# A change to a kernel

A Trainium2 kernel in raw Bass. Each change is traced through the code before it is run; then its result is given, and at the end why.

## The inputs

From the reference program:

~~~python
D_MODEL = 1024
BATCH = 1
SEQ = 512
DEPTH = 1
MLA_HEADS = 8
MLA_NOPE = 64
MLA_ROPE = 32
MLA_V = 64
MLA_QK = MLA_NOPE + MLA_ROPE
MLA_Q_RANK = 384
MLA_KV_RANK = 256
ROPE_THETA = 10000.0
NSA_HEADS = 8
NSA_KV_HEADS = 2
NSA_GROUP = NSA_HEADS // NSA_KV_HEADS
NSA_HEAD_DIM = 64
N_BRANCH = 3
CMP_BLOCK = 32
CMP_STRIDE = 16
CMP_HIDDEN = 128
SEL_BLOCK = 64
SEL_TOP_N = 16
WINDOW = 512
FORCE_SCORE = 1e4
REL_BUCKETS = 32
REL_MAX_DIST = 128
D_FF = 4 * D_MODEL
Q_BLOCK = 128
SEL_Q_BLOCK = 64
EPS = 1e-6
MLA_OUT = MLA_HEADS * MLA_V
NSA_OUT = NSA_HEADS * NSA_HEAD_DIM
MIX_WIDTH = MLA_OUT + NSA_OUT
IN_SPLIT_SIZES = (MLA_Q_RANK, MLA_KV_RANK, MLA_ROPE, NSA_HEADS * NSA_HEAD_DIM,
                  2 * N_BRANCH * NSA_KV_HEADS * NSA_HEAD_DIM, N_BRANCH * NSA_HEADS)
D_IN = sum(IN_SPLIT_SIZES)
kernel_name = "hymba_mla_nsa_hybrid_block"
_drawn_inputs = setup_inputs
def setup_inputs(seed: int = 0) -> dict:
    key = jax.random.key(seed)
    ks = jax.random.split(key, 21)
    L = DEPTH
    def nrm(k, shape, scale):
        return jax.random.normal(k, shape, jnp.float32) * scale
    def gain(k, shape):
        return 1.0 + 0.01 * jax.random.normal(k, shape, jnp.float32)
    return {
        "x": nrm(ks[0], (BATCH, SEQ, D_MODEL), 1.0),
        "ln1_g": gain(ks[1], (L, D_MODEL)),
        "w_in": nrm(ks[2], (L, D_MODEL, D_IN), D_MODEL ** -0.5),
        "mla_cq_norm_g": gain(ks[3], (L, MLA_Q_RANK)),
        "mla_ckv_norm_g": gain(ks[4], (L, MLA_KV_RANK)),
        "mla_w_uq": nrm(ks[5], (L, MLA_Q_RANK, MLA_HEADS * MLA_QK), MLA_Q_RANK ** -0.5),
        "mla_w_ukv": nrm(ks[6], (L, MLA_KV_RANK, MLA_HEADS * (MLA_NOPE + MLA_V)), MLA_KV_RANK ** -0.5),
        "mla_q_gain": gain(ks[7], (L, MLA_QK)),
        "mla_k_gain": gain(ks[8], (L, MLA_QK)),
        "nsa_q_gain": gain(ks[9], (L, NSA_HEAD_DIM)),
        "nsa_k_gain": gain(ks[10], (L, N_BRANCH, NSA_HEAD_DIM)),
        "nsa_cmp_pe": nrm(ks[11], (L, 2, CMP_BLOCK, NSA_HEAD_DIM), 0.1),
        "nsa_cmp_w1": nrm(ks[12], (L, 2, CMP_BLOCK * NSA_HEAD_DIM, CMP_HIDDEN), (CMP_BLOCK * NSA_HEAD_DIM) ** -0.5),
        "nsa_cmp_w2": nrm(ks[13], (L, 2, CMP_HIDDEN, NSA_HEAD_DIM), CMP_HIDDEN ** -0.5),
        "rel_bias": nrm(ks[14], (REL_BUCKETS, NSA_HEADS), 0.5),
        "grp_norm_mla": gain(ks[15], (L, MLA_OUT)),
        "grp_norm_nsa": gain(ks[16], (L, NSA_OUT)),
        "w_o": nrm(ks[17], (L, MIX_WIDTH, D_MODEL), MIX_WIDTH ** -0.5),
        "ln2_g": gain(ks[18], (L, D_MODEL)),
        "w_up": nrm(ks[19], (L, D_MODEL, D_FF), D_MODEL ** -0.5),
        "w_down": nrm(ks[20], (L, D_FF, D_MODEL), D_FF ** -0.5),
    }
def setup_inputs(seed=0):
    import zlib
    import numpy as np
    out = dict(_drawn_inputs(seed))
    spreads = {}
    factors = {'ln1_g': 4.749,
     'mla_cq_norm_g': 8.0,
     'mla_ckv_norm_g': 7.623,
     'mla_q_gain': 8.0,
     'mla_k_gain': 8.0,
     'nsa_q_gain': 8.0,
     'nsa_k_gain': 8.0,
     'grp_norm_mla': 8.0,
     'grp_norm_nsa': 8.0,
     'ln2_g': 7.643}
    for name, (base, spread) in spreads.items():
        noise = np.random.default_rng([zlib.crc32(name.encode()), seed]).standard_normal(out[name].shape)
        drawn = base * np.exp(spread * noise) if base else spread * noise
        out[name] = __import__('jax').numpy.asarray(drawn.astype(out[name].dtype))
    for name, factor in factors.items():
        out[name] = (out[name] * factor).astype(out[name].dtype)
    return out
~~~

## The kernel

This version passes the check below. Parts that the changes do not touch are left out, as marked.

~~~python
from contextlib import ExitStack
import concourse.bass as bass
import numpy as np
from concourse import mybir
F32 = mybir.dt.float32
F32R = mybir.dt.float32r
ALU = mybir.AluOpType
ACT = mybir.ActivationFunctionType
AX = mybir.AxisListType
P = 128
D_MODEL, SEQ, D_FF = 1024, 512, 4096
NT = SEQ // P
KD = D_MODEL // P
HEADS = 8
NOPE, ROPE, QK, VD = 64, 32, 96, 64
Q_RANK, KV_RANK = 384, 256
HD = 64
# ... lines 18 to 20 left out
BUCKETS, MAX_DIST = 32, 128
# ... lines 22 to 25 left out
IN_BLOCKS = {
# ... lines 27 to 34 left out
RAW, RING = 3, 5
STARTED = 4
PAIRS = (N_UP - STARTED) // 2
STEPS = N_UP // 4
# ... lines 39 to 50 left out
    def add(what, count, width, split=True, first=0):
        out.extend((what, i, width, split) for i in range(first, count))
# ... lines 53 to 75 left out
PIECES = weight_pieces()
PIECE_AT = {(what, i): n for n, (what, i, _, _) in enumerate(PIECES)}
X_AGAIN = PIECE_AT["w1", 3]
APART = PIECE_AT["up", 0]
SPLIT_AT = {n: m for m, n in enumerate(n for n, p in enumerate(PIECES) if p[3] and n != APART)}
SPLITS = list(SPLIT_AT)
N_WEIGHTS = PIECE_AT["P", 0]
G_AT = ["G3", "G4", "G1", "G7"]
COPIES = {}
SP_COPIES = list(range(9, 25))
# ... lines 86 to 92 stand in the diff
NEAR = 640
FAR = SEQ + SEQ - CMP_STRIDE
FAR_LEAST = CMP_STRIDE * (NC - 1) + CMP_BLOCK - 1
VEC = NEAR + FAR
class Signal:
# ... lines 98 to 100 left out
    def mark(self, key=0):
        self.count += self.step
        self.known[self.name, key] = self.count
        return self.sem, self.step
    def at(self, key=0):
        return self.sem, self.known.get((self.name, key), self.step)
UNITS = [("mla", t, h) for t in range(NT) for h in range(HEADS)]
# ... lines 108 to 149 left out
def last_user(piece):
    what, i, _, _ = PIECES[piece]
# ... lines 152 to 203 left out
for _kind, _ in OUTS:
# ... lines 205 to 217 left out
CONST_COLS = _at
def build(nc, a, out, known):
    with ExitStack() as ctx:
        base = (nc.sbuf_base + 63) // 64 * 64
        top = [base]
        def place(name, cols, dt=F32, at=None, parts=P):
            off = top[0] if at is None else at
            if at is None:
                top[0] += cols * 4
            assert off + cols * 4 <= nc.sbuf_usable_end, (name, off)
            return nc.alloc_sbuf_tensor_at(name, [parts, cols], dt, offset=off)[:, :]
        def psum(name):
            return ctx.enter_context(nc.psum_tensor(name, [P, 512], F32))[:, :]
        def signal(name, step=1):
            return Signal(nc, ctx, name, known, step)
        x_pad = place("x", NT * (D_MODEL + 4)).rearrange("p (t d) -> p t d", t=NT)
        x, x_eps, x_square = x_pad[:, :, 0:D_MODEL], x_pad[:, :, D_MODEL:D_MODEL + 1], x_pad[:, :, 0:D_MODEL + 1]
        raw = place("raw", RAW * 1024).rearrange("p (s n) -> p s n", s=RAW)
        w_hi = place("w_hi", RING * 1024, F32R).rearrange("p (s n) -> p s n", s=RING)
        w_lo = place("w_lo", RING * 1024, F32R).rearrange("p (s n) -> p s n", s=RING)
        act_hi = place("act_hi", KD * SEQ, F32R).rearrange("p (k s) -> p k s", k=KD)
        act_lo = place("act_lo", KD * SEQ, F32R).rearrange("p (k s) -> p k s", k=KD)
# ... lines 240 to 262 left out
        consts = place("consts", CONST_COLS)
# ... lines 264 to 269 left out
        warm = place("warm", 512, at=r_mla)
        c_row = place("c_row", NT * (Q_RANK + KV_RANK), at=r_mla + 4096).rearrange("p (t n) -> p t n", t=NT)
        r_mk = r_mla + NT * HEADS * P * 4
        gain_c = place("gain_c", Q_RANK + KV_RANK, at=r_mk)
        onehot = place("onehot", VEC, at=r_mk + 2560, parts=33)
        bias_vec = place("bias_vec", VEC, at=r_mk + 2560 + VEC * 4, parts=8)
# ... lines 276 to 284 stand in the diff
        qk_row = place("qk_row", 2 * HEADS * QK, at=base).rearrange("p (b n) -> p b n", b=2)
        qk_out = place("qk_out", HEADS * QK, at=base + 6144)
        qk_sq = place("qk_sq", HEADS * QK, at=base + 9216)
        rope_t = place("rope_t", HEADS * ROPE, at=base + 12288)
        nq_row = place("nq_row", 512, at=base + 14336)
        tap_planes = place("tap_planes", 4 * TAP, at=r_mk).rearrange("p (j s) -> p j s", j=4)
        bias_ct = place("bias_ct", 2 * SEQ, at=r_mk + 4 * TAP * 4).rearrange("p (g s) -> p g s", g=2)
        v_diag = place("v_diag", 2 * 256, at=r_mk + 12800).rearrange("p (g n) -> p g n", g=2)
        hid_v = place("hid_v", 2 * NC, at=r_mk + 14848).rearrange("p (g c) -> p g c", g=2)
        k_cmp = place("k_cmp", 2 * NC, at=r_mk + 15360)
# ... lines 295 to 332 left out
        def quads(tile, width=4):
            return tile.rearrange("p (c n) -> p c n", c=width)
        def job_halves(d):
# ... lines 336 to 338 left out
            k, cols = ((0, 0), (4, 2 * P), (0, 2 * P))[d - RING]
# ... lines 340 to 350 left out
        def rows_factor(g):
            if g in G_AT:
                return g_all[:, G_AT.index(g), 0, :, :], g_all[:, G_AT.index(g), 1, :, :]
            k, cols = {"B11": (0, 0), "B22": (4, 2 * P), "G6": (0, 2 * P)}[g]
# ... lines 355 to 368 left out
            return s_tmp[2 + p % 2]
        def const(name, parts=P):
            at, n = CONST_AT[name]
            return consts[0:parts, at:at + n]
        def group_gains(n):
# ... lines 374 to 379 stand in the diff
        def stat(n):
            stat_at[0] += n
            assert stat_at[0] <= 384
            return stats[:, stat_at[0] - n:stat_at[0]]
        ss_ln, rs_ln = stat(NT), stat(NT)
        ss_c, rs_c, ss_kr = stat(2 * NT), stat(2 * NT), stat(NT)
        ss_row, rs_row = stat(16), stat(16)
        neg_max = stat(8 * 2)
        den, rden = stat(8 * 4), stat(8 * 4)
# ... lines 389 to 404 stand in the diff
        sum_copied, sum_added = [signal(f"sum_copied{b}", 16) for b in range(4)], [signal(f"sum_added{b}", 16) for b in range(4)]
        up_copied, up_added = ([signal(f"{name}{b}", 16) for b in range(2 * PAIRS // BATCH)] for name in ("up_copied", "up_added"))
        hi_done, lo_done = signal("hi_done"), signal("lo_done")
        piece_used, taps_used = signal("piece_used"), signal("taps_used")
        dense_done, turned = signal("dense_done"), signal("turned")
        scores, mixed = signal("scores"), signal("mixed")
        pair_hi, pair_lo = signal("pair_hi"), signal("pair_lo")
        squares, copied, turn_hi = signal("squares"), signal("copied"), signal("turn_hi")
        probs, relu_done, factor_hi = signal("probs"), signal("relu_done"), signal("factor_hi")
        act_pt, exp_small = signal("act_pt"), signal("exp_small")
        ot_copied = signal("ot_copied")
        summed, scaled, turn_lo = signal("summed"), signal("scaled"), signal("turn_lo")
# ... lines 417 to 423 left out
        rsqrt_done, pool_step, roped = signal("rsqrt_done"), signal("pool_step"), signal("roped")
        mix_done = signal("mix_done")
        vec_dram = nc.dram_tensor("bias_by_distance", [HEADS, VEC], F32, kind="Internal").ap()
        sums_dram = nc.dram_tensor("down_sums", [len(SUM_JOBS), P, 1024], F32, kind="Internal").ap()
# ... lines 428 to 433 left out
        def raw_free(n):
            what, i, _, split = PIECES[n]
# ... lines 436 to 444 left out
        def used_by(n):
            what, i, _, _ = PIECES[n]
# ... lines 447 to 472 left out
        def latent_bank(t):
            return (S + O)[t]
# ... lines 475 to 496 left out
            return tiles[:, :, ::-1]
        def copy_quadrants(engine, kind, k):
            if kind == "up":
                engine.dma_start(up_sums[k], a["w_pairs"][k // 2, 0]).then_inc(*up_copied[k // BATCH].mark(k))
# ... lines 501 to 519 stand in the diff
                    sp.wait_ge(*raw_free(n - RAW))
                if what == "quad" and n + 1 - RAW >= PIECE_AT["quad", (0, 0)]:
                    j = PIECES[n - RAW]
                    if j[0] == "quad":
                        sp.wait_ge(*dve_step.at(("w_diff", j[1][1])))
                if what == "sum" and PIECES[n - RAW][0] == "quad":
                    sp.wait_ge(*dve_step.at(("w_diff", PIECES[n - RAW][1][1])))
                if what == "sum":
                    k = SUM_JOBS.index(i)
                    sp.wait_ge(*sum_added[k % 4].at(k))
                    source = sums_dram[k]
                elif what in ("A", "B"):
                    k = 2 * i + int(what == "B")
                    sp.wait_ge(*up_added[k // BATCH].at(BATCH * (k // BATCH) + BATCH - 1))
# ... lines 534 to 540 stand in the diff
                    sp.wait_ge(*turned.at(("orow", "mla", NT - 1)))
                    for t in range(2):
                        sp.dma_start(x[:, t, :], a["x"][t * P:(t + 1) * P, :]).then_inc(*x_back.mark(t))
                if n == PIECE_AT["wo", 5]:
                    sp.wait_ge(*mixed.at(LAST_OF[OUTS.index(("win", 3))]))
                    for t in range(2, NT):
                        sp.dma_start(x[:, t, :], a["x"][t * P:(t + 1) * P, :]).then_inc(*x_rest.mark(t))
                if n == 4:
                    sp.dma_start(gain_c, a["gain_c"]).then_inc(*gainc_in.mark())
                if n == 6:
                    sp.dma_start(consts[:, P:CONST_LOADED], a["consts"][:, P:]).then_inc(*consts_in.mark())
            for t, c in Y_ORDER:
                lo = c * 512
                if (t, c) == Y_ORDER[-1]:
                    sp.wait_ge(*y_done.at((t, "half")))
                    sp.dma_start(out[t * P:(t + 1) * P, lo:lo + 256], x[:, t, lo:lo + 256]).then_inc(*y_out.mark((t, "half")))
                    lo += 256
                sp.wait_ge(*y_done.at((t, c)))
                sp.dma_start(out[t * P:(t + 1) * P, lo:(c + 1) * 512],
                             x[:, t, lo:(c + 1) * 512]).then_inc(*y_out.mark((t, c)))
            sp.wait_ge(*y_out.at(Y_ORDER[-1]))
        @block.gpsimd
        def _(pool):
            pool.memset(half_neg, -0.5).then_inc(*pool_step.mark("half"))
            pool.memset(x_eps, (D_MODEL * EPS) ** 0.5).then_inc(*pool_step.mark("eps"))
            pool.memset(consts[0:33, CONST_AT["rel"][0]:CONST_AT["rel"][0] + 8], MASKED).then_inc(*pool_step.mark("rel0"))
            pool.wait_ge(*pool_step.at("rel0"))
            pool.dma_start(const("rel", 32), a["rel_bias"]).then_inc(*onehot_in.mark("rel"))
            def rsqrt(key, out_, in_, width, after=None):
                pool.tensor_scalar(in_, in_, 1.0 / width, EPS, ALU.mult, ALU.add).then_inc(*pool_step.mark(("ms", key)))
                pool.wait_ge(*pool_step.at(("ms", key)))
# ... lines 572 to 584 stand in the diff
            pool.wait_ge(*rsqrt_done.at(("ln1", NT - 1)))
            pool.tensor_scalar(neg_rs, rs_ln, -1.0, 1.0, ALU.mult, ALU.mult).then_inc(*pool_step.mark("neg"))
            pool.dma_start(onehot, a["onehot"]).then_inc(*onehot_in.mark("table"))
            def latent_rsqrt(b, t):
                c, width = (t, Q_RANK) if b == "cq" else (NT + t, KV_RANK)
                pool.wait_ge(*squares.at((b, t)))
                rsqrt((b, t), rs_c[:, c:c + 1], ss_c[:, c:c + 1], width)
            for t in range(NT):
                latent_rsqrt("cq", t)
            pool.wait_ge(*consts_in.at())
            pool.tensor_scalar(const("g_q"), const("g_q"), -float(QK) ** -0.5, 1.0, ALU.mult, ALU.mult).then_inc(*pool_step.mark("gq"))
            pool.tensor_scalar(const("g_nq"), const("g_nq"), -float(HD) ** -0.5, 1.0, ALU.mult, ALU.mult).then_inc(*pool_step.mark("gnq"))
            pool.wait_ge(*pool_step.at("gq"))
            for name, tab in (("g_q", tab_q), ("g_k", tab_k)):
                g = const(name)
                for n, lo, hi in ((0, 0, NOPE), (NOPE, NOPE, QK), (QK, NOPE + 16, QK), (QK + 16, NOPE, NOPE + 16)):
                    w = hi - lo
                    gain = g[:, lo:hi].unsqueeze(1).to_broadcast([P, NT, w])
# ... lines 603 to 606 left out
                ins.then_inc(*pool_step.mark(name))
# ... lines 608 to 611 left out
            ins.then_inc(*pool_step.mark("kr"))
# ... lines 613 to 617 left out
            def rotate(name, t):
# ... lines 619 to 629 left out
                ins.then_inc(*pool_step.mark(("rot", name, t)))
                pool.wait_ge(*pool_step.at(("rot", name, t)))
                pool.wait_ge(*dve_step.at(("gain", name, t)))
# ... lines 633 to 643 left out
            pool.tensor_scalar(flip, ident[:, ::-1], 1.0, 1.0, ALU.mult, ALU.mult).then_inc(*pool_step.mark("flip"))
# ... lines 645 to 650 left out
            def add_down(k, half):
# ... lines 652 to 655 left out
                rows_ = slice(64 * half, 64 * half + 64)
# ... lines 657 to 669 left out
            pool.memset(k_cmp, 0.0).then_inc(*pool_step.mark("zeros"))
# ... lines 671 to 675 left out
            def mix_row_of(g, t):
# ... lines 677 to 686 left out
                pool.tensor_scalar(mix_row[:, i % 2, :], src, rs_mix[:, at:at + 1], 1.0, ALU.mult, ALU.mult).then_inc(*mix_done.mark((g, t)))
# ... lines 688 to 700 left out
            pool.memset(x_eps, (D_MODEL * EPS) ** 0.5).then_inc(*pool_step.mark("eps again"))
# ... lines 702 to 718 left out
                add_half(2 * p)
                pool.wait_ge(*dense_done.at(("B", p)))
                add_half(2 * p + 1)
            for h in range(2 * PAIRS, 2 * len(SUM_JOBS)):
                pool.wait_ge(*job_free(1 + (h - 2 * PAIRS) * 5 // 4))
# ... lines 724 to 729 stand in the diff
                act.wait_ge(*raw_in[n % RAW].at(n))
                if n == APART:
                    act.wait_ge(*mix_done.at((0, NT - 1)))
                elif SPLIT_AT[n] >= RING:
                    act.wait_ge(*used_by(SPLITS[SPLIT_AT[n] - RING]))
                if PIECES[n][0] == "wo":
# ... lines 736 to 741 stand in the diff
            def after(group):
                for n in SPLIT_AFTER.get(group, ()):
                    split_hi(n)
            def to_hi(key, dst, cols, width):
                act.wait_ge(*turned.at(key))
                src = TD[bank_of("T", key)][:, 0:cols * width].rearrange("p (k s) -> p k s", k=cols)
                if key[0] == "mix":
                    src = backwards(src)
                act.activation(dst, src, ACT.Copy).then_inc(*turn_hi.mark(key))
            def ln1_square(t):
                act.wait_ge(*x_in[t].at())
                if t == 0:
                    act.wait_ge(*pool_step.at("eps"))
# ... lines 755 to 782 stand in the diff
            ln1_square(2)
            ln1_square(3)
            def cq_out(t):
                key = ("cq", t)
                act.wait_ge(*dense_done.at(key))
                if t:
                    act.wait_ge(*squares.at(("cq", t - 1)))
                act.wait_ge(*rsqrt_done.at(("ln1", t)))
                act.activation(square[:, 0:Q_RANK], latent_bank(t)[:, 0:Q_RANK], ACT.Square, scale=rs_ln[:, t:t + 1], accum_out=ss_c[:, t:t + 1]).then_inc(*squares.mark(key))
                act.activation(c_row[:, t, 0:Q_RANK], latent_bank(t)[:, 0:Q_RANK], ACT.Copy, scale=rs_ln[:, t:t + 1]).then_inc(*copied.mark(key))
            def ckv_out(t):
# ... lines 794 to 796 left out
                act.wait_ge(*squares.at(("ckv", t - 1) if t else ("cq", NT - 1)))
                act.activation(square[:, KV_RANK:KV_RANK + ROPE], bank[:, KV_RANK:KV_RANK + ROPE], ACT.Square, scale=rs, accum_out=ss_kr[:, t:t + 1]).then_inc(*squares.mark(("kr", t)))
                act.activation(square[:, 0:KV_RANK], bank[:, 0:KV_RANK], ACT.Square, scale=rs, accum_out=ss_c[:, NT + t:NT + t + 1]).then_inc(*squares.mark(key))
                act.activation(kr[:, t, :], bank[:, KV_RANK:KV_RANK + ROPE], ACT.Copy, scale=rs).then_inc(*copied.mark(("kr", t)))
                act.activation(c_row[:, t, Q_RANK:], bank[:, 0:KV_RANK], ACT.Copy, scale=rs).then_inc(*copied.mark(key))
# ... lines 802 to 819 left out
            def turned_out(name, t, half):
# ... lines 821 to 826 left out
                act.activation(dst, src, ACT.Copy).then_inc(*copied.mark(("turned", key)))
            def queries_out(t):
                act.wait_ge(*dense_done.at(("nq", t)))
                act.activation(n_q[:, :, t * P:(t + 1) * P], latent_bank(t).rearrange("p (r n) -> p r n", r=4),
                               ACT.Copy, scale=rs_ln[:, t:t + 1]).then_inc(*copied.mark(("nq", t)))
            for i, (name, t) in enumerate(QK_ROWS):
# ... lines 833 to 846 left out
                for c in range(2):
                    if i >= 2:
                        act.wait_ge(*roped.at(QK_ROWS[i - 2]))
                    if name == "ukv":
                        act.activation(m_v[:, t, 4 * c * VD:(4 * c + 4) * VD].rearrange("p (h n) -> p h n", h=4),
                                       src[c][:, :, NOPE:], ACT.Copy).then_inc(*copied.mark(("v", t, c)))
                    act.activation(row[:, 4 * c:4 * c + 4, 0:n], src[c][:, :, 0:n], ACT.Copy).then_inc(*copied.mark((name, t, c)))
# ... lines 854 to 863 left out
            def exp_unit(n):
# ... lines 865 to 869 left out
                if kind == "cmp":
                    act.activation(p_buf[:, n % 2, 0:nk], s_buf[:, n % 2, 0:nk], ACT.Exp, scale=-1.0).then_inc(*probs.mark(n))
# ... lines 872 to 875 left out
            def pt_out(n):
# ... lines 877 to 883 left out
                act.activation(pt_of(n)[:, 0:nk], TD[bank_of("T", ("p", n))][:, 0:nk], ACT.Copy).then_inc(*act_pt.mark(n))
            def compress_in(t):
# ... lines 886 to 888 left out
                act.wait_ge(*pool_step.at("neg"))
                act.activation(raw_cmp[:, t, :], bank[:, 0:256], ACT.Copy, scale=rs_ln[:, t:t + 1]).then_inc(*copied.mark(("raw", t)))
                act.activation(gates[:, t, :], bank[:, 256:280], ACT.Exp, scale=neg_rs[:, t:t + 1]).then_inc(*copied.mark(("cmp", t)))
            def norm_in(key):
# ... lines 893 to 905 left out
                act.activation(two_b(square), src[:, :, 0, :], ACT.Square, scale=rs).then_inc(*squares.mark(key))
                act.activation(n_v[:, t, :, :], src[:, :, 1, :], ACT.Copy, scale=rs).then_inc(*copied.mark(("nv", t)))
                act.activation(two_b(raw_row[:, t % 2, :]), src[:, :, 0, :], ACT.Copy, scale=rs).then_inc(*copied.mark(key))
            def ot_out(m):
                act.wait_ge(*mixed.at(LAST_OF[m]))
                act.activation(o_t_of(m), O[OUT_BANK[m]], ACT.Copy).then_inc(*ot_copied.mark(m))
            def pair_his(n):
                if n in PAIR_KEYS:
                    t = PAIR_KEYS[n]
                    cols = slice(t * P, (t + 1) * P)
# ... lines 916 to 921 left out
                if n in PAIR_QUERIES:
# ... lines 923 to 929 left out
                    act.activation(dst[64:128, 4:8, :], n_q[64:128, :, t * P:(t + 1) * P], ACT.Copy).then_inc(*pair_hi.mark(("q", t)))
# ... lines 931 to 952 left out
            def ln_square(t):
                act.wait_ge(*x2_done.at((1, t, 1)))
                if t == NT - 1:
                    act.wait_ge(*pool_step.at("eps again"))
                if t < NT - 1:
                    act.wait_ge(*squares.at(("ln2", t + 1)))
                act.activation(ln2_sq, x_square[:, t, :], ACT.Square, scale=D_MODEL ** -0.5, accum_out=ss_ln[:, t:t + 1]).then_inc(*squares.mark(("ln2", t)))
# ... lines 960 to 962 left out
            def keep_rows(t, half):
                act.activation(kept_rows(t, half), TD[bank_of("T", ("ln2", t, half))].rearrange("p (k s) -> p k s", k=4),
                               ACT.Copy).then_inc(*rows_kept.mark((t, half)))
            last = len(UNITS)
            for n in range(last + 6):
# ... lines 968 to 982 left out
                if u in (15, 19):
                    kv = (u - 15) // 4
                    act.wait_ge(*dve_step.at(("z", kv)))
                    act.activation(z_buf[:, 1, kv, :], z_buf[:, 0, kv, :], ACT.Exp, scale=-1.0).then_inc(*exp_small.mark(kv))
# ... lines 987 to 1010 left out
            def factor_hi_of(g, a):
# ... lines 1012 to 1014 left out
                act.activation(rows_factor(g)[0][:, :, a * P:(a + 1) * P], g_part(g, a), ACT.Copy).then_inc(*g_hi.mark((g, a)))
            def diff_hi(p):
# ... lines 1017 to 1020 left out
                act.activation(d_halves[p % 2][0], raw[:, n % RAW, 0:512], ACT.Copy).then_inc(*hi_done.mark(("d", p)))
            def squared(key, tile, scale):
                act.activation(tile, tile, ACT.Relu, scale=scale).then_inc(*pair_relu.mark(key))
                act.wait_ge(*pair_relu.at(key))
                act.activation(tile, tile, ACT.Square).then_inc(*sq_done.mark(key))
            def keep(p):
# ... lines 1027 to 1029 left out
                act.activation(pair_sum(p), pair_banks(p)[1].rearrange("p (h s) -> p h s", h=2), ACT.Copy).then_inc(*pair_kept.mark(p))
# ... lines 1031 to 1060 left out
            def job_hi(d):
# ... lines 1062 to 1064 left out
                act.activation(s_halves(d)[0], factor(d), ACT.Copy).then_inc(*factor_hi.mark(JOBS[d]))
# ... lines 1066 to 1069 left out
                else:
                    n = job_piece(d)
                    act.wait_ge(*raw_in[n % RAW].at(n))
                    src = quads(raw[:, n % RAW, :])
                act.activation(job_halves(d)[0], src, ACT.Copy).then_inc(*hi_done.mark(JOBS[d]))
# ... lines 1075 to 1093 left out
            job_hi(3)
            diagonal_square(PAIRS - 1)
            for d in range(4, len(JOBS)):
                job_hi(d)
        @block.vector
# ... lines 1099 to 1108 stand in the diff
                    ins = dve.tensor_tensor(lo[:, 0:width], raw[:, n % RAW, 0:width],
                                            hi[:, 0:width].bitcast(F32), ALU.subtract)
                ins.then_inc(*lo_done.mark(n))
            def after(group):
                for n in SPLIT_AFTER.get(group, ()):
                    split_lo(n)
            def to_lo(key, dst, hi, cols):
                dve.wait_ge(*turn_hi.at(key))
                src = TD[bank_of("T", key)][:, 0:cols * P].rearrange("p (k s) -> p k s", k=cols)
# ... lines 1118 to 1137 stand in the diff
                    dve.wait_ge(*turned.at(("ln2", t + 2, 1)))
                ins = dve.scalar_tensor_tensor(ln2_row[:, t % 2, cols], x[:, t, cols], rs_ln[:, t:t + 1], gain_ln2[:, cols], ALU.mult, ALU.mult)
                if cols.stop == D_MODEL:
                    ins.then_inc(*scaled.mark(("ln2", t)))
            def ln_lows(t, name, halves=range(2)):
                for half in halves:
                    if name == "ln2" and t >= 2:
                        dve.wait_ge(*rows_kept.at((t, half)))
# ... lines 1146 to 1160 stand in the diff
                dve.wait_ge(*turned.at("vec"))
                dve.tensor_copy(bias_vec[:, lo:hi], TD[bank_of("T", ("vec", j))][32 * j:32 * j + 8, 0:hi - lo]).then_inc(*dve_step.mark(f"vec{j}"))
            def latent_row(name, t):
                lo, hi, c = (0, Q_RANK, t) if name == "cq" else (Q_RANK, Q_RANK + KV_RANK, NT + t)
                dve.wait_ge(*rsqrt_done.at((name, t)))
                dve.wait_ge(*copied.at((name, t)))
                dve.scalar_tensor_tensor(c_row[:, t, lo:hi], c_row[:, t, lo:hi], rs_c[:, c:c + 1], gain_c[:, lo:hi],
                                         ALU.mult, ALU.mult).then_inc(*scaled.mark((name, t)))
            def latent_lo(name, t):
                lo, n = (0, 3) if name == "cq" else (3, 2)
# ... lines 1171 to 1174 left out
            dve.wait_ge(*gainc_in.at())
# ... lines 1176 to 1190 left out
            def head_sums(name, t):
# ... lines 1192 to 1196 left out
                if (name, t) == ("ukv", 0):
                    dve.wait_ge(*pool_step.at("kr"))
                dve.wait_ge(*dve_step.at(("ss", name, t)))
                if name == "uq":
                    dve.tensor_scalar(ss, ss, 1.0 / QK, EPS, ALU.mult, ALU.add).then_inc(*summed.mark((name, t)))
                else:
                    dve.tensor_scalar(ss, ss, ss_kr[:, t:t + 1], 1.0 / QK, ALU.add, ALU.mult).then_inc(*summed.mark((name, t)))
            def head_rows(name, t):
# ... lines 1205 to 1214 left out
                dve.tensor_tensor(row[:, :, 0:n], row[:, :, 0:n], rs.unsqueeze(2).to_broadcast([P, HEADS, n]),
                                  ALU.mult).then_inc(*scaled.mark((name, t)))
# ... lines 1217 to 1219 left out
                if t == 0:
                    dve.wait_ge(*pool_step.at("g_q" if name == "uq" else "g_k"))
                dve.wait_ge(*scaled.at((name, t)))
                dve.tensor_tensor(fin, row, tab[:, t, 0:QK].unsqueeze(1).to_broadcast([P, HEADS, QK]),
                                  ALU.mult).then_inc(*dve_step.mark(("gain", name, t)))
# ... lines 1225 to 1237 left out
            def low_unit(n):
# ... lines 1239 to 1244 left out
                if kind == "cmp":
# ... lines 1246 to 1255 left out
                    dve.tensor_tensor(s3, s3, nm.unsqueeze(2).to_broadcast([P, HEADS, NC]), ALU.subtract).then_inc(*lows.mark(n))
# ... lines 1257 to 1261 left out
            def pt_out(n):
# ... lines 1263 to 1269 left out
                dve.tensor_copy(pt_of(n)[:, 0:nk], TD[bank_of("T", ("p", n))][:, 0:nk]).then_inc(*dve_pt.mark(n))
            def out_row(kind, t):
# ... lines 1272 to 1282 left out
                if kind != "mla":
                    j = ("cmp", "sel", "win").index(kind)
                    dve.tensor_tensor(r, r, gates[:, t, 8 * j:8 * j + 8], ALU.mult).then_inc(*dve_step.mark(("d3", kind, t)))
# ... lines 1286 to 1293 left out
                if kind == "mla":
                    dve.tensor_tensor(heads(o_mla[:, t, :]), bank, rb, ALU.mult).then_inc(*o_used.mark((kind, t)))
                elif kind == "sel":
                    if t < 2:
                        dve.wait_ge(*mix_done.at((1, t + 2)))
                    dve.tensor_tensor(heads(o_nsa[:, t % 2, :]), bank, rb, ALU.mult).then_inc(*o_used.mark((kind, t)))
                else:
# ... lines 1301 to 1304 left out
                    dve.tensor_tensor(heads(tmp), bank, rb, ALU.mult).then_inc(*dve_step.mark(("o", kind, t)))
# ... lines 1306 to 1314 left out
            def nsa_row(key):
# ... lines 1316 to 1337 left out
                if b == "nq":
                    gain = const("g_nq").unsqueeze(1).unsqueeze(1).to_broadcast([P, 2, 4, HD])
                    dve.tensor_tensor(fin.rearrange("p (r g n) -> p g r n", r=4, g=2), row.rearrange("p (g r) n -> p g r n", g=2),
                                      gain, ALU.mult).then_inc(*scaled.mark(key))
                else:
                    gain = const("g_nk")[:, HD:3 * HD].rearrange("p (b n) -> p b n", b=2).unsqueeze(2).to_broadcast([P, 2, 2, HD])
# ... lines 1344 to 1358 left out
            def pair_los(n):
                if n - 1 in PAIR_KEYS:
                    t = PAIR_KEYS[n - 1]
                    cols = slice(t * P, (t + 1) * P)
# ... lines 1363 to 1369 left out
                if n - 1 in PAIR_QUERIES:
                    t = PAIR_QUERIES[n - 1]
                    dst = q_pairs[t % 2]
                    cols = slice(t * P, (t + 1) * P)
# ... lines 1374 to 1465 left out
                    dve.tensor_copy(gates, TD[bank_of("T", "gates")][:, 0:NT * 24].rearrange("p (t n) -> p t n", t=NT)).then_inc(*dve_step.mark("gates"))
# ... lines 1467 to 1469 left out
                    dve.tensor_copy(bias_c[:, :, g, :], TD[bank_of("T", ("bc", g))].rearrange("p (t n) -> p t n", t=NT)).then_inc(*dve_step.mark(("bc", g)))
# ... lines 1471 to 1539 left out
            def factor_low(g, a):
                hi, lo = (h[:, :, a * P:(a + 1) * P] for h in rows_factor(g))
# ... lines 1542 to 1548 left out
            def diff_lo(p):
                n = PIECE_AT["P", p]
                hi, lo = d_halves[p % 2]
# ... lines 1552 to 1555 left out
            def cross_out(p):
                x_, _, _ = pair_banks(p)
# ... lines 1558 to 1566 left out
            def diagonal_out(p):
                x_, _, _ = pair_banks(p)
# ... lines 1569 to 1621 left out
            def factor_lo_of(d):
                hi, lo = s_halves(d)
                dve.wait_ge(*factor_hi.at(JOBS[d]))
                dve.tensor_tensor(lo, factor(d), hi.bitcast(F32), ALU.subtract).then_inc(*factor_lo.mark(JOBS[d]))
            def weight_lo_of(d):
                m, i = JOBS[d]
                hi, lo = job_halves(d)
# ... lines 1629 to 1722 left out
        def _(pe):
# ... lines 1724 to 1744 left out
            def turn(key, tiles, freed_by, kind="T", step=P):
# ... lines 1746 to 1752 left out
            def turn_ln(name, t, kind="T"):
                rows_ = ln2_row
# ... lines 1755 to 1775 left out
            def expand(name, t, c):
# ... lines 1777 to 1779 left out
                pe.wait_ge(*turn_lo.at(("cq" if name == "uq" else "ckv", t)))
# ... lines 1781 to 1787 left out
            def turn_heads(name, t):
                pe.wait_ge(*roped.at((name, t)))
                for half in range(2):
                    turn((name, t, half), [qk_out[:, (4 * half + h) * QK:(4 * half + h + 1) * QK] for h in range(4)],
                         (copied, ("turned", (name, t, half))))
# ... lines 1793 to 1799 stand in the diff
                for j in range(2):
                    k = 2 * i + j
                    ins = three(dst, (act_hi[:, k, t * P:(t + 1) * P], act_lo[:, k, t * P:(t + 1) * P]), n,
                                (h[:, j * n:(j + 1) * n], l[:, j * n:(j + 1) * n]), k == 0, k == KD - 1)
                if i == 3:
                    ins.then_inc(*dense_done.mark((name, t)))
                elif t == NT - 1:
                    used(ins, name, i)
            def turn_latent(name, t):
                lo, n = (0, 3) if name == "cq" else (Q_RANK, 2)
                pe.wait_ge(*scaled.at((name, t)))
                turn((name, t), [c_row[:, t, lo + k * P:lo + (k + 1) * P] for k in range(n)], (turn_lo, (name, t)))
            def vecs():
                pair = [take("D", ("vec", j), (dve_step, f"vec{j + 2}")) for j in range(2)]
                for j in range(4):
                    lo, hi = 512 * j, min(512 * (j + 1), VEC)
                    known["bank", "T", ("vec", j)] = 2 + known["bank", "D", ("vec", j % 2)]
# ... lines 1817 to 1829 stand in the diff
                    latent_part("ckv", i, t)
                if i == 1:
                    pe.wait_ge(*onehot_in.at("table"))
                    vecs()
                if i in (1, 2):
                    turn_latent("cq", 2 * i - 2)
                    turn_latent("cq", 2 * i - 1)
# ... lines 1837 to 1921 left out
            def mix_pair(n):
                kind, t, _ = UNITS[n]
# ... lines 1924 to 1949 left out
            def hidden(kv, quarter):
# ... lines 1951 to 1955 left out
                pe.wait_ge(*raw_in[n % RAW].at(n))
# ... lines 1957 to 2092 left out
            def sum_products(p):
                _, z_, w_ = pair_banks(p)
# ... lines 2095 to 2171 left out
def shape_constants():
    p = np.arange(P)
    mask = np.where(SEQ - 1 - p[:, None] - np.arange(SEQ)[None, :] >= 0, 0.0, MASKED).astype(np.float32)
    half = ROPE // 2
# ... lines 2176 to 2180 left out
    onehot = np.zeros((BUCKETS + 1, VEC), np.float32)
    onehot[t5_bucket(dist), np.arange(VEC)] = -1.0
    onehot[:, dist < 0] = 0.0
    onehot[BUCKETS, dist < 0] = 1.0
    return np.eye(P, dtype=np.float32), mask, rope.reshape(P, -1), onehot
def kernel(**inputs):
# ... lines 2187 to 2191 left out
    w_in, w_up, w_down, w_o = v["w_in"][0], v["w_up"][0], v["w_down"][0], v["w_o"][0]
    weights = np.zeros((N_WEIGHTS, P, 1024), np.float32)
    for n, (what, i, width, _) in enumerate(PIECES[:N_WEIGHTS]):
# ... lines 2195 to 2197 left out
        elif what in ("uq", "ukv"):
# ... lines 2199 to 2208 left out
    own = np.stack([up[:, 0, :, 0], up[:, 1, :, 1]], axis=2)
    pairs = np.stack([own, np.stack([up[:, 0, :, 1], up[:, 1, :, 0]], axis=2), np.stack([up[:, 1, :, 0], up[:, 0, :, 1]], axis=2)],
                     axis=1).reshape(PAIRS, 3, P, 1024)
    down = w_down.reshape(STEPS, 2, 2, P, 2, 512).transpose(1, 4, 0, 3, 2, 5).reshape(4, STEPS, P, 1024)
    ident, mask, rope, onehot = shape_constants()
    pe = v["nsa_cmp_pe"][0].reshape(2, CMP_BLOCK // 2, P).transpose(2, 0, 1).reshape(P, -1)
    w2 = v["nsa_cmp_w2"][0].transpose(1, 0, 2).reshape(P, -1)
    g_grp = np.concatenate([v["grp_norm_mla"].reshape(-1), v["grp_norm_nsa"].reshape(-1)]).reshape(-1, P).T
    consts = np.concatenate([ident, mask, rope, rows(v["mla_q_gain"]), rows(v["mla_k_gain"]), rows(v["nsa_q_gain"]),
                             rows(v["nsa_k_gain"]), pe, w2, g_grp], axis=1)
# ... lines 2219 to 2225 stand in the diff
    arrays = {k: np.ascontiguousarray(x) for k, x in arrays.items()}
    known = {}
    for _ in range(2):
        nc = bacc.Bacc("TRN2", target_bir_lowering=False, num_devices=1)
        ins = {k: nc.dram_tensor(k, x.shape, mybir.dt.from_np(x.dtype), kind="ExternalInput").ap() for k, x in arrays.items()}
        out = nc.dram_tensor("y", (SEQ, D_MODEL), F32, kind="ExternalOutput").ap()
        build(nc, ins, out, known)
    r = run_bass_kernel_spmd(nc, [arrays], core_ids=[0])
    return np.asarray(r.results[0]["y"]).reshape(1, SEQ, D_MODEL)
~~~

## The check

Each version is built for the chip and then run in the instruction-level simulator with its race detector on. The run must end, and the outputs must be finite and agree with the reference within bounds. A version can fail by a data race, a semaphore race, a deadlock, NaN or inf, wrong values, a read of memory that it has not written, or a refusal by the build. The simulator fills memory that was never written with NaN and refuses most reads of bytes that still belong to an earlier tile.

## Change 1, to the kernel above

~~~diff
--- before.py
+++ after.py
@@ -86,7 +86,8 @@
 COPIES_ALL = [("up", k) for k in range(2 * PAIRS)] + [("down", k) for k in range(len(SUM_JOBS))]
 for _n, _copy in zip(SP_COPIES, COPIES_ALL):
     COPIES.setdefault(_n, []).append(_copy)
-TURNED_AT, ROWS_AT = {0: (0,), 2: (1,), 3: (2, 3)}, {4: (0, 1, 2, 3)}
+TURNED_AT = {0: [(0, 0)], 2: [(1, 0), (2, 0), (3, 0)], 3: [(0, 1)], 4: [(1, 1), (2, 1), (3, 1)]}
+ROWS_AT = {4: (0, 1), 5: (2, 3)}
 UNIT_COPIES = {2 * _i: _copy for _i, _copy in enumerate(COPIES_ALL[len(SP_COPIES):])}
 Y_ORDER = [(0, 1), (1, 1), (2, 0), (3, 0), (2, 1), (3, 1), (0, 0), (1, 0)]
 TAP = CMP_STRIDE + SEQ + CMP_STRIDE
@@ -276,9 +277,8 @@
         c_hi = place("c_hi", 5 * SEQ, F32R, at=r_bias).rearrange("p (k s) -> p k s", k=5)
         c_lo = place("c_lo", 5 * SEQ, F32R, at=r_bias + 5 * SEQ * 4).rearrange("p (k s) -> p k s", k=5)
         x_later = place("x_t", (NT - 1) * D_MODEL, at=r_work).rearrange("p (t k s) -> p t k s", t=NT - 1, k=KD)
-        x_first = place("x_first", KD + D_MODEL, at=r_mk + 24576)
-        gain1 = x_first[:, 0:KD]
-        x_t = [x_first[:, KD:].rearrange("p (k s) -> p k s", k=KD)] + [x_later[:, t, :, :] for t in range(NT - 1)]
+        x_first = place("x_first", D_MODEL, at=r_mk + 24576).rearrange("p (k s) -> p k s", k=KD)
+        x_t = [x_first] + [x_later[:, t, :, :] for t in range(NT - 1)]
         ln_sq = place("ln_sq", D_MODEL + 1, at=r_mk + 16384)
         ln2_row = place("ln2_row", 2 * D_MODEL, at=r_mk).rearrange("p (b n) -> p b n", b=2)
         ln2_sq = place("ln2_sq", D_MODEL + 1, at=r_mk + 8192)
@@ -374,6 +374,9 @@
             i = PIECES[n][1]
             k = 4 * (i // 4) + 2 * (i % 2)
             return [const("g_grp")[:, j:j + 1] for j in (k, k + 1)]
+        def norm_gains(n):
+            k = 2 * PIECES[n][1]
+            return [gain1[:, j:j + 1] for j in (k, k + 1)]
         ident = const("ident")
         rope = const("rope").rearrange("p (t n) -> p t n", t=NT)
         stat_at = [0]
@@ -389,16 +392,16 @@
         half_neg = stat(8)
         ss_mix, rs_mix = stat(2 * NT), stat(2 * NT)
         pe_col, pe_lo, kc_ss, kc_rs = stat(2), stat(2), stat(1), stat(1)
-        neg_rs = stat(NT)
+        neg_rs, gain1 = stat(NT), stat(KD)
         banks = [psum(f"bank{i}") for i in range(8)]
         D, T, S, O = banks[0:2], banks[2:4], banks[4:6], banks[6:8]
         TD = T + D
         x_in = [signal(f"x_in{t}", 16) for t in range(NT)]
-        xt_in = [signal(f"xt_in{t}", 16) for t in range(NT)]
+        xt_in = [[signal(f"xt_in{t}{half}", 16) for half in range(2)] for t in range(NT)]
         x_back, x_rest = signal("x_back", 16), signal("x_rest", 16)
         raw_in = [signal(f"raw_in{s}", 16) for s in range(RAW)]
         ident_in = signal("ident_in", 16)
-        consts_in, gainc_in = signal("consts_in", 16), signal("gainc_in", 16)
+        consts_in, gainc_in, gain1_in = signal("consts_in", 16), signal("gainc_in", 16), signal("gain1_in", 16)
         onehot_in, vec_out = signal("onehot_in", 16), signal("vec_out", 16)
         bias_in, biasc_in = signal("bias_in", 16), signal("biasc_in", 16)
         gain2_in, y_out = signal("gain2_in", 16), signal("y_out", 16)
@@ -501,19 +504,18 @@
             else:
                 m, step = SUM_JOBS[k]
                 engine.dma_start(sums_dram[k], a["w_down"][SUMS[m][0], step]).then_inc(*sum_copied[k // 8].mark(k))
+        first_piece_in = raw_in[0].mark(0)
         block = ctx.enter_context(nc.Block())
         @block.sync
         def _(sp):
             def load_x(t):
                 sp.dma_start(x[:, t, :], a["x"][t * P:(t + 1) * P, :]).then_inc(*x_in[t].mark())
-            def load_turned(t):
-                if t == 0:
-                    sp.dma_start(x_first, a["x_first"]).then_inc(*xt_in[0].mark())
-                else:
-                    sp.dma_start(x_t[t], a["x_t"][t - 1].rearrange("p (k s) -> p k s", k=KD)).then_inc(*xt_in[t].mark())
+            def load_turned(t, half):
+                ks = slice(4 * half, 4 * half + 4)
+                sp.dma_start(x_t[t][:, ks, :], a["x_t"][t].rearrange("p (k s) -> p k s", k=KD)[:, ks, :]).then_inc(*xt_in[t][half].mark())
             for n, (what, i, width, split) in enumerate(PIECES):
-                for t in TURNED_AT.get(n, ()):
-                    load_turned(t)
+                for t, half in TURNED_AT.get(n, ()):
+                    load_turned(t, half)
                 for t in ROWS_AT.get(n, ()):
                     load_x(t)
                 if n >= RAW:
@@ -534,7 +536,8 @@
                     source = up_sums[k]
                 else:
                     source = a["w_pairs"][i, 0] if what == "P" else a["w_down"][i[0], i[1]] if what == "quad" else a["weights"][n, :, 0:width]
-                sp.dma_start(raw[:, n % RAW, 0:width], source).then_inc(*raw_in[n % RAW].mark(n))
+                if n:
+                    sp.dma_start(raw[:, n % RAW, 0:width], source).then_inc(*raw_in[n % RAW].mark(n))
                 for copy in COPIES.get(n, ()):
                     copy_quadrants(sp, *copy)
                 if n == X_AGAIN:
@@ -572,13 +575,6 @@
                 n = in_.shape[1]
                 pool.tensor_tensor(out_, in_, half_neg[0:in_.shape[0], 0:n], ALU.pow).then_inc(*rsqrt_done.mark(key))
             pool.wait_ge(*pool_step.at("half"))
-            pool.wait_ge(*xt_in[0].at())
-            for t in range(1, NT):
-                pool.wait_ge(*xt_in[t].at())
-                for half in range(2):
-                    rows_ = x_t[t][:, 4 * half:4 * half + 4, :]
-                    pool.tensor_tensor(rows_, rows_, gain1[:, 4 * half:4 * half + 4].unsqueeze(2).to_broadcast([P, 4, P]),
-                                       ALU.mult).then_inc(*pool_step.mark(("xg", t, half)))
             for t in range(NT):
                 pool.wait_ge(*squares.at(("ln1", t)))
                 pool.tensor_tensor(rs_ln[:, t:t + 1], ss_ln[:, t:t + 1], half_neg[:, 0:1], ALU.pow).then_inc(*rsqrt_done.mark(("ln1", t)))
@@ -724,6 +720,8 @@
                 add_half(h)
         @block.scalar
         def _(act):
+            act.dma_start(raw[:, 0, 0:PIECES[0][2]], a["weights"][0, :, 0:PIECES[0][2]]).then_inc(*first_piece_in)
+            act.dma_start(gain1, a["ln1_g"]).then_inc(*gain1_in.mark())
             act.dma_start(ident, a["consts"][:, 0:P]).then_inc(*ident_in.mark())
             def split_hi(n):
                 width, hi = PIECES[n][2], halves_of(n)[0]
@@ -736,6 +734,14 @@
                     act.wait_ge(*consts_in.at())
                     for j, gain in enumerate(group_gains(n)):
                         ins = act.activation(hi[:, 512 * j:512 * j + 512], raw[:, n % RAW, 512 * j:512 * j + 512], ACT.Copy, scale=gain)
+                elif PIECES[n][0] in IN_BLOCKS:
+                    if n == 0:
+                        act.wait_ge(*gain1_in.at())
+                    for j, gain in enumerate(norm_gains(n)):
+                        cols = slice(j * width // 2, (j + 1) * width // 2)
+                        ins = act.activation(hi[:, cols], raw[:, n % RAW, cols], ACT.Copy, scale=gain)
+                        if j == 0:
+                            ins.then_inc(*hi_done.mark((n, 0)))
                 else:
                     ins = act.activation(hi[:, 0:width], raw[:, n % RAW, 0:width], ACT.Copy)
                 ins.then_inc(*hi_done.mark(n))
@@ -755,28 +761,22 @@
                 if t:
                     act.wait_ge(*squares.at(("ln1", t - 1)))
                 act.activation(ln_sq, x_square[:, t, :], ACT.Square, scale=D_MODEL ** -0.5, accum_out=ss_ln[:, t:t + 1]).then_inc(*squares.mark(("ln1", t)))
-            def first_his(ks):
-                act.wait_ge(*xt_in[0].at())
-                for k in ks:
-                    ins = act.activation(act_hi[:, k, 0:P], x_t[0][:, k, :], ACT.Copy, scale=gain1[:, k:k + 1])
-                    if k % 2:
-                        ins.then_inc(*turn_hi.mark(("ln1", 0, k // 2)))
-            def ln1_his(t):
-                for half in range(2):
-                    act.wait_ge(*pool_step.at(("xg", t, half)))
-                    act.activation(act_hi[:, 4 * half:4 * half + 4, t * P:(t + 1) * P], x_t[t][:, 4 * half:4 * half + 4, :],
-                                   ACT.Copy).then_inc(*turn_hi.mark(("ln1", t, half)))
+            def ln1_hi(t, half):
+                act.wait_ge(*xt_in[t][half].at())
+                act.activation(act_hi[:, 4 * half:4 * half + 4, t * P:(t + 1) * P], x_t[t][:, 4 * half:4 * half + 4, :],
+                               ACT.Copy).then_inc(*turn_hi.mark(("ln1", t, half)))
             act.wait_ge(*pool_step.at("half"))
             act.activation(neg_rs, half_neg[:, 0:NT], ACT.Copy)
-            first_his(range(4))
+            ln1_hi(0, 0)
             split_hi(SPLITS[0])
-            first_his(range(4, KD))
             split_hi(SPLITS[1])
+            for t in range(1, NT):
+                ln1_hi(t, 0)
             split_hi(SPLITS[2])
-            ln1_his(1)
-            ln1_his(2)
+            ln1_hi(0, 1)
             split_hi(SPLITS[3])
-            ln1_his(3)
+            for t in range(1, NT):
+                ln1_hi(t, 1)
             ln1_square(0)
             ln1_square(1)
             split_hi(SPLITS[4])
@@ -1099,10 +1099,17 @@
         def _(dve):
             def split_lo(n):
                 width, (hi, lo) = PIECES[n][2], halves_of(n)
-                dve.wait_ge(*hi_done.at(n))
+                dve.wait_ge(*hi_done.at((n, 0) if PIECES[n][0] in IN_BLOCKS else n))
                 if PIECES[n][0] == "wo":
                     for j, gain in enumerate(group_gains(n)):
                         cols = slice(512 * j, 512 * j + 512)
+                        ins = dve.scalar_tensor_tensor(lo[:, cols], raw[:, n % RAW, cols], gain,
+                                                       hi[:, cols].bitcast(F32), ALU.mult, ALU.subtract)
+                elif PIECES[n][0] in IN_BLOCKS:
+                    for j, gain in enumerate(norm_gains(n)):
+                        cols = slice(j * width // 2, (j + 1) * width // 2)
+                        if j:
+                            dve.wait_ge(*hi_done.at(n))
                         ins = dve.scalar_tensor_tensor(lo[:, cols], raw[:, n % RAW, cols], gain,
                                                        hi[:, cols].bitcast(F32), ALU.mult, ALU.subtract)
                 else:
@@ -1118,20 +1125,11 @@
                 if key[0] == "mix":
                     src = backwards(src)
                 dve.tensor_tensor(dst, src, hi.bitcast(F32), ALU.subtract).then_inc(*turn_lo.mark(key))
-            def first_lows(ks):
-                for k in ks:
-                    if k % 2 == 0:
-                        dve.wait_ge(*turn_hi.at(("ln1", 0, k // 2)))
-                    ins = dve.scalar_tensor_tensor(act_lo[:, k, 0:P], x_t[0][:, k, :], gain1[:, k:k + 1],
-                                                   act_hi[:, k, 0:P].bitcast(F32), ALU.mult, ALU.subtract)
-                    if k % 2:
-                        ins.then_inc(*turn_lo.mark(("ln1", 0, k // 2)))
-            def ln1_lows(t):
-                for half in range(2):
-                    ks, cols = slice(4 * half, 4 * half + 4), slice(t * P, (t + 1) * P)
-                    dve.wait_ge(*turn_hi.at(("ln1", t, half)))
-                    dve.tensor_tensor(act_lo[:, ks, cols], x_t[t][:, ks, :], act_hi[:, ks, cols].bitcast(F32),
-                                      ALU.subtract).then_inc(*turn_lo.mark(("ln1", t, half)))
+            def ln1_low(t, half):
+                ks, cols = slice(4 * half, 4 * half + 4), slice(t * P, (t + 1) * P)
+                dve.wait_ge(*turn_hi.at(("ln1", t, half)))
+                dve.tensor_tensor(act_lo[:, ks, cols], x_t[t][:, ks, :], act_hi[:, ks, cols].bitcast(F32),
+                                  ALU.subtract).then_inc(*turn_lo.mark(("ln1", t, half)))
             def ln2_rows(t, cols=slice(0, D_MODEL)):
                 dve.wait_ge(*rsqrt_done.at(("ln2", t)))
                 if t + 2 < NT:
@@ -1146,15 +1144,16 @@
                     to_lo((name, t, half), act_lo[:, 4 * half:4 * half + 4, t * P:(t + 1) * P],
                           act_hi[:, 4 * half:4 * half + 4, t * P:(t + 1) * P], 4)
             dve.memset(warm, 1.0).then_inc(*dve_step.mark("warm"))
-            first_lows(range(4))
+            ln1_low(0, 0)
             split_lo(SPLITS[0])
-            first_lows(range(4, KD))
             split_lo(SPLITS[1])
+            for t in range(1, NT):
+                ln1_low(t, 0)
             split_lo(SPLITS[2])
-            ln1_lows(1)
-            ln1_lows(2)
+            ln1_low(0, 1)
             split_lo(SPLITS[3])
-            ln1_lows(3)
+            for t in range(1, NT):
+                ln1_low(t, 1)
             split_lo(SPLITS[4])
             def vec_out_of(j):
                 lo, hi = 512 * j, min(512 * (j + 1), VEC)
@@ -1793,7 +1792,7 @@
             def latent_part(name, i, t):
                 n = BLOCK_COLS[name]
                 dst = latent_bank(t)[:, 0:n]
-                pe.wait_ge(*turn_lo.at(("ln1", t, i // 2 if t else i)))
+                pe.wait_ge(*turn_lo.at(("ln1", t, i // 2)))
                 if name == "ckv" and i == 0:
                     pe.wait_ge(*copied.at(("cq", t)))
                 h, l = piece(name, i)
@@ -1817,13 +1816,14 @@
                     ins = pe.matmul(pair[j % 2][32 * j:32 * j + 8, 0:hi - lo], const("rel", 33), onehot[:, lo:hi], start=True, stop=True)
                 ins.then_inc(*turned.mark("vec"))
             pe.wait_ge(*dve_step.at("warm"))
-            for _ in range(3):
-                pe.matmul(latent_bank(NT - 1), warm[:, 0:P], warm, start=True, stop=True)
+            for n in (512, 512, 256):
+                pe.matmul(latent_bank(NT - 1)[:, 0:n], warm[:, 0:P], warm[:, 0:n], start=True, stop=True)
             for t in range(NT):
-                for i in range(3):
+                for i in range(2):
                     latent_part("cq", i, t)
-            for t in range(NT):
-                latent_part("cq", 3, t)
+            for i in (2, 3):
+                for t in range(NT):
+                    latent_part("cq", i, t)
             pe.wait_ge(*ident_in.at())
             for i in range(4):
                 for t in range(NT):
@@ -2219,7 +2219,7 @@
     assert consts.shape[1] == CONST_LOADED
     x_t = v["x"][0].reshape(NT, P, KD, P).transpose(0, 3, 2, 1).reshape(NT, P, D_MODEL)
     arrays = {
-        "x": v["x"][0], "x_t": x_t[1:], "x_first": np.concatenate([v["ln1_g"].reshape(KD, P).T, x_t[0]], axis=1), "weights": weights, "w_down": down, "w_pairs": pairs, "consts": consts, "onehot": onehot, "rel_bias": v["rel_bias"],
+        "x": v["x"][0], "x_t": x_t, "ln1_g": v["ln1_g"].reshape(KD, P).T, "weights": weights, "w_down": down, "w_pairs": pairs, "consts": consts, "onehot": onehot, "rel_bias": v["rel_bias"],
         "gain_c": rows(v["mla_cq_norm_g"], v["mla_ckv_norm_g"]),
         "gain_ln2": rows(v["ln2_g"]),
     }
~~~

### Trace

1. Hunks in order.
 - `TURNED_AT`/`ROWS_AT`: now (t, half) pairs; x rows move to n=4 and n=5.
 - `x_first` shrinks by KD columns; `x_t[0]` is all of it, at r_mk+24576.
 - New `norm_gains(n)`: two [P,1] columns of `gain1`.
 - `gain1` becomes `stat(KD)`; `xt_in` becomes 4x2 signals; new `gain1_in`.
 - `first_piece_in = raw_in[0].mark(0)` before the block; `load_turned(t, half)`; SP skips the DMA of piece 0.
 - Pool loses the gain multiply on x_t and its `xt_in` waits.
 - ACT issues piece 0 and `gain1` DMAs; `split_hi` scales w_in pieces in two halves; `ln1_hi(t, half)` copies x_t unscaled.
 - DVE `split_lo` and `ln1_low` follow suit.
 - PE: `latent_part` waits on `i // 2`; shorter warm-up; new loop order.
 - Host: `x_t` whole, `ln1_g` as its own array.

2. Algebra. Before, activations held x*g; now x alone, and weights hold w*g. Does the gain column match the weight row? The PE uses `k = 2 * i + j` and columns `h[:, j*n:(j+1)*n]`; `norm_gains` gives columns 2i and 2i+1. The host array is `v["ln1_g"].reshape(KD, P).T`, so entry [p,k] is g[k*128+p]. `x_t` by `transpose(0, 3, 2, 1)` has partition p holding feature k*128+p. They agree. The half cut `j * width // 2` equals n if the width is 2n. For cq, n is 384, giving cuts 0, 384, 768; the width list is left out, but two k blocks per piece are what the PE reads. `rs_ln` scaling of results is untouched, and the printed gate and compress paths also take banks scaled by `rs_ln` or `neg_rs`. No gain is lost or applied twice: the old multiplies on x_t are all removed.

3. Space of `gain1`. Printed stat columns: 8 + 8+8+4 = 28; 32 gives 60; 16 gives 76; 64 gives 140; half_neg 8 gives 148; mix 16 gives 164; 6 gives 170; neg_rs 4 gives 174; gain1 8 gives 182. The assertion allows 384. `x_first` now ends at r_mk+28672, formerly 28704; `ln_sq` ends at r_mk+20484. No new overlap.

4. Who writes `gain1` before its first read? `act.dma_start(gain1, a["ln1_g"]).then_inc(*gain1_in.mark())`. The first reader is ACT in `split_hi(0)`, after `if n == 0: act.wait_ge(*gain1_in.at())`, provided PIECES[0] is a w_in piece; the first splits feed `latent_part("cq", ...)`, which fits. DVE reads it only after `hi_done.at((n, 0))`, incremented by an ACT instruction behind that wait. Later pieces inherit it on both queues. Closed.

5. `raw_in[0]` is incremented by an ACT DMA for piece 0 (to 16) and an SP DMA for piece 3 (to 32). Could piece 3 increments help satisfy the wait for 16? The Trainium skill warns that two DMAs in flight on one semaphore can do that. SP at n=3 first runs `sp.wait_ge(*raw_free(n - RAW))`, for piece 0. The body of `raw_free` is left out; for a split piece its release has to follow the halves, whose last is `lo_done.mark(n)`, after `hi_done` of piece 0, after ACT's wait for 16. So the two are not in flight together. The mark is made before any engine body, so counts run 16, 32, 48 in piece order, with `if n:` preventing a second mark.

6. Split ordering for piece 0. ACT: half 0 writes hi columns 0..383 and increments for (0,0); half 1 writes 384..767 and increments for 0. lo half 0 carries no increment, but the Trainium skill's PSUM page has the VectorE queue strict FIFO, and half 0 stands ahead of the marked instruction, so `lo_done` stands for both. The two halves touch disjoint columns. For "wo", `split_lo` still waits the full key. `hi_done` is raised only by ACT here, so counts stay monotonic.

7. Operand legality. ACT Copy has a [P,1] SBUF scale, F32R output; `scalar_tensor_tensor` has two SBUF tensors and a pointer scalar, all starting at partition 0. With equal start quadrants, the hang rule in the VectorE page does not apply. Nothing is in PSUM.

8. Deadlock on the early stretch. SP: x_t(0,0); piece 1; x_t(1..3,0); piece 2; x_t(0,1); wait piece 0 free; piece 3; x_t(1..3,1), x 0 and 1; wait piece 1 free; piece 4; x 2 and 3; wait piece 2 free. ACT: hi(0,0), split 0, split 1, hi(1..3,0), split 2, hi(0,1), split 3, hi(1..3,1), squares 0 and 1, split 4, squares 2 and 3. DVE has the same order. Split 3 needs piece 3, needing only lo 0. hi(1,1) needs a DMA issued after piece 3, whose wait is lo 0. Split 4 needs lo 1. Squares 2 and 3 need loads issued before SP waits for piece 2. No cycle.

9. PE order. t=0: i=0,1; likewise t=1,2,3; then i=2 for t=0..3; then i=3. First waits: turn_lo (0,0) and pieces 0, 1; for t=3, low(3,0), all placed before lo 2 in the DVE stream. i=2 at t=0 needs low(0,1); at t=1 needs low(1,1), which stands after lo 3 on DVE; lo 3 needs only piece 3. Each t has its own bank, `(S + O)[t]`; the k=0 product comes first and k=7 last, so interleaving does not split a bank's group. Piece 0 is released at t=3, i=0, after all users; pieces 1 and 2 likewise. `SPLITS[5]` waits for that release and comes later on ACT.

10. Reuse of the x_t region. Could a later writer of r_work overtake a DVE read of x_t[3]? `cq_out(0)` waits dense_done("cq",0), set at i=3, t=0. In PE order that follows i=2, t=3, which waits turn_lo (ln1,3,1), the last read of x_t. The old order gave the same reach. Pool work past `latent_rsqrt` waits `squares` of cq, behind dense_done. Before that Pool writes only statistics and `onehot` at r_mk+2560..9152, away from 24576.

11. Removed Pool block: its `xg` increments were awaited by `ln1_his`, also removed; `ln1_hi` waits `xt_in[t][half]` instead. `x_t[t][:, ks, :]` takes k 0..3 or 4..7, matching the ACT read. The `eps` wait remains in `ln1_square(0)`. Surviving printed readers of `turn_lo` use `i // 2`, which gives 0,0,1,1, matching the marks.

12. Warm-up: the widths 512, 512, 256 write the bank of t=3; its first cq product starts afresh with `k == 0`. `warm` is memset and waited for.

13. Semaphore count rises by five (four in xt_in, one gain1_in). The full total cannot be formed from the printed lines.

14. No fault follows. The riskiest new access is the two-queue use of `raw_in[0]`, closed by `sp.wait_ge(*raw_free(n - RAW))` at n=3. Remaining doubt lies in the left-out piece widths and the left-out users of old keys. The forecast is a pass.

Verdict before the run: it passes the check (chance of passing: 86 in 100).

### Result

The version passed the check. It also gave the right result on a Trainium2 chip.

## Why change 1 passed

A near version failed with a semaphore race:

~~~text
SemaphoreRace: SP (I-143) increments semaphore 104:xt_in0 from 16 to 32 and is not ordered after Activation (I-1093)'s wait for it >= 16, which can be met by SP (I-137) (incremented it to 16) and also by this update: on hardware the wait may pass after either.
~~~

From that version to this one:

~~~diff
--- before.py
+++ after.py
@@ -398,5 +398,5 @@
         TD = T + D
         x_in = [signal(f"x_in{t}", 16) for t in range(NT)]
-        xt_in = [signal(f"xt_in{t}", 16) for t in range(NT)]
+        xt_in = [[signal(f"xt_in{t}{half}", 16) for half in range(2)] for t in range(NT)]
         x_back, x_rest = signal("x_back", 16), signal("x_rest", 16)
         raw_in = [signal(f"raw_in{s}", 16) for s in range(RAW)]
@@ -513,5 +513,5 @@
             def load_turned(t, half):
                 ks = slice(4 * half, 4 * half + 4)
-                sp.dma_start(x_t[t][:, ks, :], a["x_t"][t].rearrange("p (k s) -> p k s", k=KD)[:, ks, :]).then_inc(*xt_in[t].mark(half))
+                sp.dma_start(x_t[t][:, ks, :], a["x_t"][t].rearrange("p (k s) -> p k s", k=KD)[:, ks, :]).then_inc(*xt_in[t][half].mark())
             for n, (what, i, width, split) in enumerate(PIECES):
                 for t, half in TURNED_AT.get(n, ()):
@@ -763,5 +763,5 @@
                 act.activation(ln_sq, x_square[:, t, :], ACT.Square, scale=D_MODEL ** -0.5, accum_out=ss_ln[:, t:t + 1]).then_inc(*squares.mark(("ln1", t)))
             def ln1_hi(t, half):
-                act.wait_ge(*xt_in[t].at(half))
+                act.wait_ge(*xt_in[t][half].at())
                 act.activation(act_hi[:, 4 * half:4 * half + 4, t * P:(t + 1) * P], x_t[t][:, 4 * half:4 * half + 4, :],
                                ACT.Copy).then_inc(*turn_hi.mark(("ln1", t, half)))
~~~

The easiest place to break is splitting each x_t load into two DMAs. Each tile t now has a first-half load (t=0 at n=0, the others at n=2) and a second-half load (t=0 at n=3, the others at n=4). `for t, half in TURNED_AT.get(n, ())` runs before `sp.wait_ge(*raw_free(n - RAW))`, so for t=0 SP passes no wait between the two issues.

The near version kept one `xt_in[t]` per tile and used `.mark(half)`. For t=0, I-137 raises it to 16 and I-143 to 32, while Activation I-1093 waits for 16. Nothing orders I-143 after that wait, as the message says. The Trainium skill's DMA page gives the mechanism: up to 16 engines post increments separately, so 16 can include the second load's early increments, and it asks for one semaphore per in-flight slot.

Here `xt_in` holds two signals per t; `.mark()` goes to `xt_in[t][half]` and `ln1_hi` waits on the same one, each counting once to 16. The rule comes from the message and the DMA page. The kernel before the change had one load per t. The near version on a chip: not run.

`raw_in[0]` is shared by pieces 0 and 3, but `raw_free(0)` stands ahead of piece 3; its body is left out.

The trace in hindsight. The forecast was right, but the protection was only listed, without its reason: step 1 has `xt_in` becoming 4x2 signals and step 11 has `ln1_hi` waiting `xt_in[t][half]`. No step asked what one semaphore per t would do; step 5 raised that hazard only for `raw_in[0]`, which step 14 called the riskiest.

Step 10 is false in "Pool writes only statistics and `onehot`": Pool also writes `x_eps` and the `rel` columns of `consts`. Step 11 is false in "Surviving printed readers of `turn_lo` use `i // 2`": `latent_part` does, while `expand` waits on the keys "cq" or "ckv".

Step 5 rested on the unprinted `raw_free`, and steps 2 and 6 on unprinted widths. The pass and the chip run settle the doubts about widths and old keys for these inputs.

To carry over. When one DMA is split into two that can be in flight together, check that each part has its own semaphore, or that the second is ordered after the wait for the first or after the first's full completion increment.
